# Neighbourhood attention: key rows trimmed to the rows the query bands can reach, in scores, softmax, probability turns and value products

A Trainium2 kernel in raw Bass, reviewed for correctness before it was run.

## The reference

~~~python
import jax, jax.numpy as jnp
from jax import lax
import numpy as np
D_MODEL = 1024
BATCH = 1
SEQ = 2048
DEPTH = 1
HEAD_DIM = 64
NA_HEADS = 8
SWA_HEADS = 8
SWA_KV_HEADS = 2
A_WIDTH = NA_HEADS * HEAD_DIM
B_WIDTH = SWA_HEADS * HEAD_DIM
B_KV_WIDTH = SWA_KV_HEADS * HEAD_DIM
MIX_WIDTH = A_WIDTH + B_WIDTH
IN_WIDTH = 3 * A_WIDTH + B_WIDTH + 2 * B_KV_WIDTH
GRID_W = 64
NA_ROWS_MAX = 8
NA_COLS = 16
NA_QROWS = 2
NA_QCOLS = 16
NA_HCOLS = NA_COLS + NA_QCOLS
SWA_WINDOW = 128
SWA_BLOCK = 128
ROPE_THETA = 500000.0
ROPE_DIM = HEAD_DIM // 4
D_FF = -(-8 * D_MODEL // (3 * 256)) * 256
RMS_EPS = 1e-6
NEG_INF = -1e30
kernel_name = "hybrid_natten_swa_sink_encoder_block"
def rmsnorm(x, g):
    xf = x.astype(jnp.float32)
    y = xf * lax.rsqrt(jnp.mean(xf * xf, axis=-1, keepdims=True) + RMS_EPS)
    return (y * g.astype(jnp.float32)).astype(x.dtype)
def partial_rope(x, pos):
    inv_freq = ROPE_THETA ** (-jnp.arange(0, ROPE_DIM, 2, dtype=jnp.float32) / ROPE_DIM)
    ang = pos.astype(jnp.float32)[:, None] * inv_freq[None, :]
    cos = jnp.cos(ang)[None, :, None, :]
    sin = jnp.sin(ang)[None, :, None, :]
    xr = x[..., :ROPE_DIM].astype(jnp.float32)
    x1, x2 = xr[..., : ROPE_DIM // 2], xr[..., ROPE_DIM // 2:]
    rot = jnp.concatenate([x1 * cos - x2 * sin, x2 * cos + x1 * sin], axis=-1)
    return jnp.concatenate([rot.astype(x.dtype), x[..., ROPE_DIM:]], axis=-1)
def _axis_windows(n, k, q_blk, halo):
    nb = n // q_blk
    q_pos = np.arange(n).reshape(nb, q_blk)
    start = np.clip(q_pos - k // 2, 0, n - k)
    h0 = np.clip(q_pos[:, 0] - k // 2, 0, n - halo)
    k_pos = h0[:, None] + np.arange(halo)[None, :]
    ok = (k_pos[:, None, :] >= start[:, :, None]) & (k_pos[:, None, :] < start[:, :, None] + k)
    off = k_pos[:, None, :] - q_pos[:, :, None]
    return q_pos, k_pos, ok, off
def neighbourhood_attention(q, k, v, rpb):
    b, s, h, d = q.shape
    rows = s // GRID_W
    kr = min(NA_ROWS_MAX, rows)
    hr = min(kr + NA_QROWS, rows)
    _, r_keys, r_ok, r_off = _axis_windows(rows, kr, NA_QROWS, hr)
    _, c_keys, c_ok, c_off = _axis_windows(GRID_W, NA_COLS, NA_QCOLS, NA_HCOLS)
    rb, cb = rows // NA_QROWS, GRID_W // NA_QCOLS
    nq, nk = NA_QROWS * NA_QCOLS, hr * NA_HCOLS
    key_idx = (r_keys[:, None, :, None] * GRID_W + c_keys[None, :, None, :]).astype(np.int32)
    key_idx = key_idx.reshape(-1)
    kb = jnp.take(k, key_idx, axis=1).reshape(b, rb, cb, nk, h, d)
    vb = jnp.take(v, key_idx, axis=1).reshape(b, rb, cb, nk, h, d)
    qb = q.reshape(b, rb, NA_QROWS, cb, NA_QCOLS, h, d).transpose(0, 1, 3, 2, 4, 5, 6)
    qb = qb.reshape(b, rb, cb, nq, h, d)
    mask = (r_ok[:, None, :, None, :, None] & c_ok[None, :, None, :, None, :]).reshape(rb, cb, nq, nk)
    r_idx = np.clip(r_off + NA_ROWS_MAX - 1, 0, 2 * NA_ROWS_MAX - 2).astype(np.int32)
    c_idx = np.clip(c_off + NA_COLS - 1, 0, 2 * NA_COLS - 2).astype(np.int32)
    bias = rpb[:, r_idx[:, None, :, None, :, None], c_idx[None, :, None, :, None, :]]
    bias = bias.reshape(h, rb, cb, nq, nk).transpose(1, 2, 0, 3, 4).astype(jnp.float32)
    scale = HEAD_DIM ** -0.5
    logits = jnp.einsum('bnmqhd,bnmkhd->bnmhqk', qb, kb).astype(jnp.float32) * scale + bias
    logits = jnp.where(mask[:, :, None], logits, NEG_INF)
    p = jax.nn.softmax(logits, axis=-1).astype(vb.dtype)
    o = jnp.einsum('bnmhqk,bnmkhd->bnmqhd', p, vb)
    o = o.reshape(b, rb, cb, NA_QROWS, NA_QCOLS, h, d).transpose(0, 1, 3, 2, 4, 5, 6)
    return o.reshape(b, s, h, d)
def windowed_gqa_sink(q, k, v, sink):
    b, s, hq, d = q.shape
    hkv = k.shape[2]
    g = hq // hkv
    nb = s // SWA_BLOCK
    qb = q.reshape(b, nb, SWA_BLOCK, hkv, g, d)
    def band(t):
        tp = jnp.pad(t, ((0, 0), (SWA_BLOCK, SWA_BLOCK), (0, 0), (0, 0)))
        tp = tp.reshape(b, nb + 2, SWA_BLOCK, hkv, d)
        return jnp.concatenate([tp[:, :-2], tp[:, 1:-1], tp[:, 2:]], axis=2)
    kb, vb = band(k), band(v)
    q_pos = np.arange(nb)[:, None] * SWA_BLOCK + np.arange(SWA_BLOCK)[None, :]
    k_pos = (np.arange(nb)[:, None] - 1) * SWA_BLOCK + np.arange(3 * SWA_BLOCK)[None, :]
    mask = ((np.abs(q_pos[:, :, None] - k_pos[:, None, :]) <= SWA_WINDOW)
            & (k_pos[:, None, :] >= 0) & (k_pos[:, None, :] < s))
    scale = HEAD_DIM ** -0.5
    logits = jnp.einsum('bnqkgd,bnjkd->bnkgqj', qb, kb).astype(jnp.float32) * scale
    logits = jnp.where(mask[None, :, None, None], logits, NEG_INF)
    sk = sink.astype(jnp.float32).reshape(hkv, g)[None, None, :, :, None, None]
    m = jnp.maximum(jnp.max(logits, axis=-1, keepdims=True), sk)
    p = jnp.exp(logits - m)
    denom = jnp.sum(p, axis=-1, keepdims=True) + jnp.exp(sk - m)
    p = (p / denom).astype(vb.dtype)
    o = jnp.einsum('bnkgqj,bnjkd->bnqkgd', p, vb)
    return o.reshape(b, s, hq, d)
def setup_inputs(seed: int = 0) -> dict:
    key = jax.random.key(seed)
    ks = jax.random.split(key, 14)
    f32 = jnp.float32
    def nrm(k, shape, scale):
        return jax.random.normal(k, shape, f32) * scale
    def gain(k, shape):
        return 1.0 + 0.05 * jax.random.normal(k, shape, f32)
    return {
        "x": jax.random.normal(ks[0], (BATCH, SEQ, D_MODEL), f32),
        "g_norm_mix": gain(ks[1], (DEPTH, D_MODEL)),
        "w_in": nrm(ks[2], (DEPTH, D_MODEL, IN_WIDTH), D_MODEL ** -0.5),
        "na_rpb": nrm(ks[3], (DEPTH, NA_HEADS, 2 * NA_ROWS_MAX - 1, 2 * NA_COLS - 1), 0.2),
        "swa_sink": nrm(ks[4], (DEPTH, SWA_HEADS), 0.5),
        "g_out_na": gain(ks[5], (DEPTH, A_WIDTH)),
        "g_out_swa": gain(ks[6], (DEPTH, B_WIDTH)),
        "w_out": nrm(ks[7], (DEPTH, MIX_WIDTH, D_MODEL), MIX_WIDTH ** -0.5),
        "g_norm_ffn": gain(ks[8], (DEPTH, D_MODEL)),
        "w_gate": nrm(ks[9], (DEPTH, D_MODEL, D_FF), D_MODEL ** -0.5),
        "w_up": nrm(ks[10], (DEPTH, D_MODEL, D_FF), D_MODEL ** -0.5),
        "w_down": nrm(ks[11], (DEPTH, D_FF, D_MODEL), D_FF ** -0.5),
        "g_final": gain(ks[12], (D_MODEL,)),
    }
def reference(x, g_norm_mix, w_in, na_rpb, swa_sink, g_out_na, g_out_swa, w_out,
              g_norm_ffn, w_gate, w_up, w_down, g_final):
    b, s, _ = x.shape
    pos = jnp.arange(s, dtype=jnp.int32)
    split_at = [A_WIDTH, 2 * A_WIDTH, 3 * A_WIDTH, 3 * A_WIDTH + B_WIDTH,
                3 * A_WIDTH + B_WIDTH + B_KV_WIDTH]
    for l in range(DEPTH):
        h = rmsnorm(x, g_norm_mix[l])
        proj = h @ w_in[l]
        qa, ka, va, qb, kb, vb = jnp.split(proj, split_at, axis=-1)
        qa = qa.reshape(b, s, NA_HEADS, HEAD_DIM)
        ka = ka.reshape(b, s, NA_HEADS, HEAD_DIM)
        va = va.reshape(b, s, NA_HEADS, HEAD_DIM)
        qb = partial_rope(qb.reshape(b, s, SWA_HEADS, HEAD_DIM), pos)
        kb = partial_rope(kb.reshape(b, s, SWA_KV_HEADS, HEAD_DIM), pos)
        vb = vb.reshape(b, s, SWA_KV_HEADS, HEAD_DIM)
        oa = neighbourhood_attention(qa, ka, va, na_rpb[l]).reshape(b, s, A_WIDTH)
        ob = windowed_gqa_sink(qb, kb, vb, swa_sink[l]).reshape(b, s, B_WIDTH)
        o = jnp.concatenate([rmsnorm(oa, g_out_na[l]), rmsnorm(ob, g_out_swa[l])], axis=-1)
        x = x + o @ w_out[l]
        h = rmsnorm(x, g_norm_ffn[l])
        x = x + (jax.nn.silu(h @ w_gate[l]) * (h @ w_up[l])) @ w_down[l]
    return rmsnorm(x, g_final)
_drawn_inputs = setup_inputs
def setup_inputs(seed=0):
    import zlib
    import numpy as np
    out = dict(_drawn_inputs(seed))
    spreads = {}
    factors = {'swa_sink': 8.0}
    for name, (base, spread) in spreads.items():
        noise = np.random.default_rng([zlib.crc32(name.encode()), seed]).standard_normal(out[name].shape)
        drawn = base * np.exp(spread * noise) if base else spread * noise
        out[name] = __import__('jax').numpy.asarray(drawn.astype(out[name].dtype))
    for name, factor in factors.items():
        out[name] = (out[name] * factor).astype(out[name].dtype)
    return out
~~~

## The kernel before

This version passed the check below.

Parts that the change does not touch are left out, as marked.

~~~python
from contextlib import ExitStack
import numpy as np
import concourse.bass as bass
from concourse import mybir
ALU = mybir.AluOpType
ACT = mybir.ActivationFunctionType
F32 = mybir.dt.float32
F32R = mybir.dt.float32r
P = 128
BANK = 512
D = 1024
S = 2048
HD = 64
GW = 64
NAH, SWH, SWKV = 8, 8, 2
AW = NAH * HD
KT = D // P
NT = S // P
HS = S // 2
HT = NT // 2
FF = 2816
EPS = 1e-6
SCALE = HD ** -0.5
HEADS = 2 * NAH + SWH + SWKV
ROPE = HD // 4
HALF = ROPE // 2
MASKED = 1e30
ROWS_REL, COLS_REL = 16, 48
BIAS_COLS = 1280
PAD_R, PAD_C = 23, 63
def project_phase(nc, x, g_mix, w_in, rpb, cos2, sin2, ident_in, zeros_in, qk_dram,
                  v_near_dram, v_win_dram, pad_dram, rel_dram, near_mask_in, near_pool):
    with ExitStack() as ctx:
        def sb(name, shape, dt=F32):
            return ctx.enter_context(nc.sbuf_tensor(name, shape, dt))
        def sem(name):
            return nc.alloc_semaphore(name)
        XS, RAW = 3, 4
# ... lines 39 to 58 left out
        mm = ctx.enter_context(nc.psum_tensor("proj_psum", [P, 4, BANK], F32))
        tp = ctx.enter_context(nc.psum_tensor("turn_psum", [P, 2, 2 * BANK], F32))
# ... lines 61 to 84 left out
        AHEAD = 6
        QK_STEPS = 32
        STEPS = QK_STEPS + 3 * NT
# ... lines 88 to 121 left out
        def store_v(eng, t, second_row, sems):
            for w in range(4):
                c0 = key_col(w)
                at = (2 * (t % 2) + second_row) * 32
                eng.dma_start(v_near_dram[t // 2, w, at:at + 32, :],
                              tok[second_row * GW + c0:second_row * GW + c0 + 32, t % 2, 0:AW]).then_inc(sems[t % 2], 16)
        @block.sync
        def _(sp):
# ... lines 130 to 139 left out
            for m in range(QK_STEPS):
                p, tb, g = m // 16, m // 4 % 4, m % 4
                r0, cols = p * AW + g * P, slice(tb * BANK, (tb + 1) * BANK)
                sp.wait_ge(res_lo, m + 1)
                for part, stage in enumerate((out_hi, out_lo)):
                    src = stage[:, m % 2, :].bitcast(F32)
                    sp.dma_start(qk_dram[part, r0:r0 + P, cols], src) \
                        .then_inc(stored[m % 2], 16)
                if m == 15:
# ... lines 149 to 152 left out
            for t in range(3 * NT):
                p, tt = 2 + t // NT, t % NT
                rows = slice(tt * P, (tt + 1) * P)
                m = QK_STEPS + t - NT
                if p == 2:
# ... lines 158 to 160 left out
                if p == 4:
                    sp.wait_ge(tok_done, t + 1)
                    sp.dma_start(v_win_dram[rows, :], tok[:, t % 2, P:2 * P]) \
                        .then_inc(v_stored[t % 2], 16)
                if t == NT:
# ... lines 166 to 175 left out
                for part, stage in enumerate((out_hi, out_lo)):
                    src = stage[:, m % 2, :].bitcast(F32)
                    if p == 3:
                        sp.dma_start(qk_dram[part, 8 * P:12 * P, rows].rearrange("(g p) s -> p g s", p=P),
                                     src.rearrange("p (g s) -> p g s", g=4)).then_inc(stored[m % 2], 16)
                    else:
                        sp.dma_start(qk_dram[part, 12 * P:13 * P, rows], src[:, 0:P]).then_inc(stored[m % 2], 16)
            for i in range(2):
                sp.wait_ge(stored[i], 16 * (QK_STEPS + 2 * NT))
# ... lines 185 to 214 left out
        def _(act):
# ... lines 216 to 223 left out
            def turn_hi(t):
                act.wait_ge(turned, t + 1)
                nc.scalar.copy(hT_hi[:, :, t * P:(t + 1) * P],
                               tp[:, t % 2, :].rearrange("p (k s) -> p k s", k=KT)).then_inc(h_hi_done, 1)
            def root(n, spare):
                act.wait_ge(x_in[n % XS], 16 * (n // XS + 1))
# ... lines 230 to 243 left out
            def turn_tok_hi(t):
                m, w = QK_STEPS + t - NT, 4 * P if t < 2 * NT else P
                act.wait_ge(tok_turned, t - NT + 1)
                act.wait_ge(stored[m % 2], 32 * (m // 2))
                nc.scalar.copy(out_hi[:, m % 2, 0:w], tp[:, t % 2, 0:w]).then_inc(res_hi, 1)
            stage_spare = out_hi[:].bitcast(F32).rearrange("p a b -> p (a b)")
            for n in range(AHEAD):
# ... lines 251 to 275 left out
        def _(dve):
            def turn_lo(t):
                dve.wait_ge(h_hi_done, t + 1)
                nc.vector.tensor_tensor(hT_lo[:, :, t * P:(t + 1) * P],
                                        tp[:, t % 2, :].rearrange("p (k s) -> p k s", k=KT),
                                        hT_hi[:, :, t * P:(t + 1) * P], ALU.subtract).then_inc(h_lo_done, 1)
            def normed_tile(n):
# ... lines 283 to 316 left out
            def turn_tok_lo(t):
                m, w = QK_STEPS + t - NT, 4 * P if t < 2 * NT else P
                dve.wait_ge(res_hi, m + 1)
                nc.vector.tensor_tensor(out_lo[:, m % 2, 0:w], tp[:, t % 2, 0:w], out_hi[:, m % 2, 0:w],
                                        ALU.subtract).then_inc(res_lo, 1)
            nc.vector.memset(inv[:, NT - 1:NT], 1.0).then_inc(ones_set, 1)
# ... lines 323 to 350 left out
        def _(pe):
            def turn_tile(n):
# ... lines 353 to 355 left out
                for k in range(KT):
                    last = pe.transpose(tp[:, n % 2, k * P:(k + 1) * P], xn[:, k * P:(k + 1) * P], ident[:])
                last.then_inc(turned, 1)
            def turn_tok(t):
                pe.wait_ge(roped, t - NT + 1)
                if t - NT >= 2:
                    pe.wait_ge(res_lo, QK_STEPS + t - NT - 1)
                for g in range(4 if t < 2 * NT else 1):
                    last = pe.transpose(tp[:, t % 2, g * P:(g + 1) * P], tok[:, t % 2, g * P:(g + 1) * P], ident[:])
                last.then_inc(tok_turned, 1)
            pe.wait_ge(const_in, 32)
            for n in range(AHEAD - 1):
                turn_tile(n)
            for m in range(QK_STEPS):
                p, tb, g = m // 16, m // 4 % 4, m % 4
                cols, toks = slice(g * P, (g + 1) * P), slice(tb * BANK, (tb + 1) * BANK)
                pe.wait_ge(w_lo_done, 4 * p + g + 1)
                pe.wait_ge(h_lo_done, min(4 * tb + 4, NT) if p == 0 else NT)
                if m >= 4:
                    pe.wait_ge(res_lo, m - 3)
                for k in range(KT):
                    pe.matmul(mm[:, m % 4, :], w_hi[:, k, cols], hT_hi[:, k, toks], start=(k == 0), stop=False)
                    pe.matmul(mm[:, m % 4, :], w_hi[:, k, cols], hT_lo[:, k, toks], start=False, stop=False)
                    last = pe.matmul(mm[:, m % 4, :], w_lo[:, k, cols], hT_hi[:, k, toks], start=False,
                                     stop=(k == KT - 1))
                    if k % 2 and k < KT - 1 and m == QK_STEPS - 1:
                        last.then_inc(panel_read, 1)
                last.then_inc(proj_done, 1)
                if m + AHEAD - 1 < NT:
                    turn_tile(m + AHEAD - 1)
            for t in range(3 * NT):
                m, p = QK_STEPS + t, 2 + t // NT
                w, toks = BANK if p < 4 else 2 * P, slice(t % NT * P, (t % NT + 1) * P)
                if t < 4:
                    pe.wait_ge(res_lo, m - 3)
                else:
                    pe.wait_ge(tok_done, t - 3)
                for k in range(KT):
                    pe.wait_ge(w_lo_done, 8 + 4 * (p - 2) + (k // 2 if p < 4 else k // 4) + 1)
                    pe.matmul(mm[:, m % 4, 0:w], hT_hi[:, k, toks], w_hi[:, k, 0:w], start=(k == 0), stop=False)
                    pe.matmul(mm[:, m % 4, 0:w], hT_hi[:, k, toks], w_lo[:, k, 0:w], start=False, stop=False)
                    last = pe.matmul(mm[:, m % 4, 0:w], hT_lo[:, k, toks], w_hi[:, k, 0:w], start=False,
                                     stop=(k == KT - 1))
                    if k % 2 and k < KT - 1 and t % NT == NT - 1:
                        last.then_inc(panel_read, 1)
                last.then_inc(proj_done, 1)
                if t > NT:
                    turn_tok(t - 1)
            turn_tok(3 * NT - 1)
class Tiles:
    def __init__(self, near):
        self.near = near
        self.unit = 256 if near else 128
        self.portions = [(0, 1), (1, 3), (3, 5), (5, 8)] if near else [(0, 2), (2, 6), (6, 10), (10, 16)]
    def chunks(self, t):
        if self.near:
            return key_rows(t // 4)[1] // 4
        return 2 if t in (0, NT - 1) else 3
    def new_portions(self, t):
        def last(t):
            end = sum(key_rows(t // 4)) // 4 if self.near else min(t + 2, NT)
            return next(i for i, (lo, hi) in enumerate(self.portions) if end <= hi)
        return range(0 if t == 0 else last(t - 1) + 1, last(t) + 1)
    def keys(self, ap, t):
        if self.near:
            (r0, rows), c0 = key_rows(t // 4), key_col(t % 4)
            return ap.rearrange("p (r c) -> p r c", c=GW)[:, r0:r0 + rows, c0:c0 + 32]
        k0 = max(t - 1, 0) * P
        return ap[:, k0:k0 + self.chunks(t) * P]
    def value_chunk(self, t, j):
        if self.near:
            return (key_rows(t // 4)[0] // 4 + j) * 4 + t % 4
        return max(t - 1, 0) + j
    def score_cols(self, t):
        n = self.chunks(t) * P
        if self.near:
            return 0, 0, n
        if t == 0:
            return 1 + P, 1 + P, 2 + 3 * P
        return (1, 0, 1 + n) if t == NT - 1 else (1, 1, 2 + n)
def attention_phase(nc, qk_dram, v_near_dram, v_win_dram, rel_dram, win_mask_in, sink_in, ident_in,
                    o_dram, near_pool, w_pool, w_out, g_na, g_swa):
    NEAR, WIN = Tiles(True), Tiles(False)
    ROUNDS, NEAR_ROUNDS, UNITS = 8, 4, 2 * NT
    TURN_LAG, PV_LAG, NORM_LAG = 5, 7, 2
    OUT_LAG = PV_LAG + 1
    SC_BUFS, SN_BUFS, PT_BANKS, PT_BUFS, O_BANKS = 4, 8, 2, 4, 2
    W = 3 * P + 2
    ROW_KINDS = ((0, 12, 4, 1), (384, 16, 0, 3), (896, 12, 0, 4))
    with ExitStack() as ctx:
        def sb(n, shape, dt=F32):
            return ctx.enter_context(nc.sbuf_tensor(f"att_{n}", shape, dt))
        def sem(n):
            return nc.alloc_semaphore(f"att_{n}")
        q_st = sb("q_stack", [P, 2, S], F32R)
        k_st = sb("k_stack", [P, 2, 2, S], F32R)
        v_sb = sb("values", [P, 32, P])
        ident = sb("ident", [P, P])
        sn = sb("neg_scores", [P, SN_BUFS, BANK])
        pr = sb("probs", [P, SN_BUFS, BANK])
        pt = sb("probs_turned", [P, PT_BUFS, 4 * P])
        o_st = sb("o_stage", [P, 2, BANK])
        negmax = sb("negmax", [P, SN_BUFS])
        total = sb("total", [P, SN_BUFS])
        rtotal = sb("rtotal", [P, SN_BUFS])
        win_mask = sb("win_mask", [P, 3 * P])
        sinks = sb("sinks", [P, SWH])
        w_raw = sb("w_out_raw", [P, 2, D])
        gcol = sb("g_out", [P, KT])
        rel, mask, bias = near_pool
        sc = ctx.enter_context(nc.psum_tensor("att_scores", [P, 4, BANK], F32))
        tp = ctx.enter_context(nc.psum_tensor("att_turned", [P, 2, BANK], F32))
        op = ctx.enter_context(nc.psum_tensor("att_out", [P, 2, BANK], F32))
        q_in = [sem(f"q_in{b}") for b in range(4)]
        k_in = [sem(f"k_in{b}") for b in range(4)]
        v_in = [sem(f"v_in{b}") for b in range(4)]
        ident_arrived, win_in, rel_in = sem("ident_in"), sem("win_in"), sem("rel_in")
        bias_made, sinks_negated = sem("bias_made"), sem("sinks_negated")
        w_in, gains_in = [sem(f"w_out_in{i}") for i in range(2)], sem("gains_in")
        w_scaled, w_hi_done, w_lo_done = sem("w_scaled"), sem("w_hi_done"), sem("w_lo_done")
        scored, shifted, exped = sem("scored"), sem("shifted"), sem("exped")
        sink_set, may_shift = sem("sink_set"), sem("may_shift")
        summed, probs_done = sem("summed"), sem("probs_done")
        p_turned, pt_copied = sem("p_turned"), sem("pt_copied")
        pv_done, o_copied = sem("pv_done"), sem("o_copied")
        o_stored = [sem(f"o_stored{i}") for i in range(2)]
        def stream(eng, stages):
            deepest = max(lag for lag, _ in stages)
            def step(kind, next_kind, r, s, first=False, last=False):
                for lag, stage in stages:
                    u = s - lag
                    if (first and u < 0) or (last and u >= UNITS):
# ... lines 488 to 504 left out
        def _(sp):
            heads = qk_dram.rearrange("l (h d) s -> l d h s", d=HD)
            def load_q(kind, r, b):
                qs = slice(b * BANK, (b + 1) * BANK)
                pair = bass.ds(2 * r, 2) if kind.near else bass.ds(2 * NAH - NEAR_ROUNDS + r, 2, SWH // SWKV)
                for part in range(2):
                    sp.dma_start(f32(q_st[part * HD:(part + 1) * HD, :, qs]), heads[part, :, pair, qs]) \
                        .then_inc(q_in[b], 16)
            def load_k(kind, r, b):
                lo, hi = kind.portions[b]
                ks = slice(lo * kind.unit, hi * kind.unit)
                pair = bass.ds(NAH + 2 * r, 2) if kind.near else slice(2 * NAH + SWH, HEADS)
                for part in range(2):
                    for twice in range(2):
                        sp.dma_start(f32(k_st[twice * HD:(twice + 1) * HD, :, part, ks]), heads[part, :, pair, ks]) \
                            .then_inc(k_in[b], 16)
            def load_v(kind, r, b):
                lo, hi = kind.portions[b]
                if kind.near:
                    sp.dma_start(v_sb[:, 4 * lo:4 * hi, :],
                                 v_near_dram[lo:hi, :, :, bass.ds(r * P, P)].rearrange("g w p f -> p (g w) f")) \
                        .then_inc(v_in[b], 16)
                else:
                    sp.dma_start(v_sb[:, lo:hi, :], v_win_dram[lo * P:hi * P, :].rearrange("(c p) f -> p c f", p=P)) \
                        .then_inc(v_in[b], 16)
            def load_rel(r):
# ... lines 531 to 535 left out
            def advance(kind, r):
                load_keys = kind.near or isinstance(r, int)
                for b in range(4):
                    sp.wait_ge(scored, UNITS * r + 8 * (b + 1))
                    load_q(kind, r + 1, b)
                    if load_keys:
                        load_k(kind, r + 1, b)
                        sp.wait_ge(pv_done, PT_BUFS // 2 + NT * r + 4 * (b + 1))
                        load_v(kind, r + 1, b)
                    store(r, b)
# ... lines 546 to 570 left out
        def _(pool):
            def make_bias(r):
                pool.wait_ge(rel_in, 16 * r + 16)
                for kind, (at, rows, j0, freed) in enumerate(ROW_KINDS):
                    pool.wait_ge(shifted, UNITS * r + 8 * freed)
                    for e in range(2):
                        for ck, c0 in enumerate((16, 8, 0)):
                            out = bias[:, e, ck, at:at + rows * 32].rearrange("p (r c) -> p r c", c=32)
                            m = mask[:, ck, at:at + rows * 32].rearrange("p (r c) -> p r c", c=32)
                            b = rel[:, e, :].rearrange("p (j c) -> p j c", c=COLS_REL)[:, j0:j0 + rows, c0:c0 + 32]
                            last = nc.gpsimd.tensor_tensor(out, m, b, ALU.subtract)
                    last.then_inc(bias_made, 1)
            def load_w(k):
                if k < 4:
                    pool.dma_start(w_raw[:, k % 2, :], w_out[k * P:(k + 1) * P, :]).then_inc(w_in[k % 2], 32)
                    return
                for e in range(2):
                    r0 = AW + (k - 4 + 4 * e) * HD
                    pool.dma_start(w_raw[e * HD:(e + 1) * HD, k % 2, :], w_out[r0:r0 + HD, :]) \
                        .then_inc(w_in[k % 2], 16)
            pool.sem_inc(rel_in, 16)
            with pool.Fori(0, NEAR_ROUNDS) as r:
                make_bias(r)
            with nc.allow_non_contiguous_dma(reason="gains, one for each partition"):
                pool.dma_start(gcol[:, 0:4], g_na.rearrange("a (k p) -> p (a k)", p=P)).then_inc(gains_in, 16)
                for e in range(2):
                    pool.dma_start(gcol[e * HD:(e + 1) * HD, 4:8],
                                   g_swa[:, e * 4 * HD:(e + 1) * 4 * HD].rearrange("a (k p) -> p (a k)", p=HD)) \
                        .then_inc(gains_in, 16)
            load_w(0)
            load_w(1)
            pool.wait_ge(gains_in, 48)
            pool.wait_ge(shifted, UNITS * (NEAR_ROUNDS + 1))
            for k in range(KT):
                raw, w_hi, w_lo = w_raw[:, k % 2, :], w_pool[:, k, :], w_pool[:, KT + k, :]
                pool.wait_ge(w_in[k % 2], 32 * (k // 2 + 1))
                nc.gpsimd.tensor_scalar(raw, raw, gcol[:, k:k + 1], None, ALU.mult).then_inc(w_scaled, 1)
                pool.wait_ge(w_scaled, k + 1)
                nc.gpsimd.tensor_copy(w_hi, raw).then_inc(w_hi_done, 1)
                pool.wait_ge(w_hi_done, k + 1)
                nc.gpsimd.tensor_tensor(w_lo, raw, w_hi, ALU.subtract).then_inc(w_lo_done, 1)
                if k + 2 < KT:
                    pool.wait_ge(w_lo_done, k + 1)
                    load_w(k + 2)
        @block.scalar
        def _(act):
            def exp(kind, r, u):
                i, t = u % SN_BUFS, u // 2
                _, lo, hi = kind.score_cols(t)
                act.wait_ge(shifted, UNITS * (r + 1) + u + 1)
                act.wait_ge(p_turned, UNITS * r + u + 1)
                nc.scalar.activation(pr[:, i, lo:hi], sn[:, i, lo:hi], ACT.Exp, bias=negmax[:, i:i + 1],
                                     scale=-1.0, accum_out=total[:, i:i + 1]).then_inc(exped, 1)
            def copy_turned(kind, r, u):
                n = kind.chunks(u // 2) * P
                act.wait_ge(p_turned, SN_BUFS + UNITS * r + u + 1)
                act.wait_ge(pv_done, PT_BUFS // 2 + NT * r + u // 2 - 1)
                nc.scalar.copy(pt[:, u % PT_BUFS, 0:n], tp[:, u % 2, 0:n]).then_inc(pt_copied, 1)
            stream(act, [(TURN_LAG, copy_turned), (0, exp)])
        @block.vector
        def _(dve):
            def shift(kind, r, u):
                e, i, t = u % 2, u % SN_BUFS, u // 2
                n = kind.chunks(t) * P
                c0, _, _ = kind.score_cols(t)
                dve.wait_ge(exped, UNITS * r + u + 1)
                if kind.near:
                    if u % 8 == 0 and t // 4 != 2:
                        dve.wait_ge(bias_made, 3 * r + {0: 1, 1: 2, 3: 3}[t // 4])
                    b, cb = t // 4, t % 4
                    at, ck = {0: 0, 1: 384, 2: 384, 3: 896}[b], {0: 0, 1: 1, 2: 1, 3: 2}[cb]
                    add, start = bias[:, e, ck, at:at + n], 3.0e38
                else:
                    if isinstance(r, int) and r == NEAR_ROUNDS and u == 0:
                        dve.wait_ge(win_in, 32)
                        nc.vector.tensor_scalar(sinks[:], sinks[:], -1.0, None, ALU.mult).then_inc(sinks_negated, 1)
                        dve.wait_ge(sinks_negated, 1)
                    if u < SN_BUFS:
                        dve.sem_inc(may_shift, 1)
                        nc.vector.tensor_copy(sn[:, i, 0:W:W - 1],
                                              sinks[:, bass.ds(r - NEAR_ROUNDS + 4 * e, 1)].broadcast_to([P, 2])) \
                            .then_inc(sink_set, 1)
                        dve.wait_ge(sink_set, SN_BUFS * (r - NEAR_ROUNDS) + u + 1)
                    add, start = win_mask[:, c0 - 1:c0 - 1 + n], sn[:, i, 0:1]
                dve.wait_ge(scored, UNITS * r + u + 1)
                dve.sem_inc(may_shift, 1)
                nc.vector.tensor_tensor_reduce(sn[:, i, c0:c0 + n], sc[:, u % SC_BUFS, 0:n], add, 1.0, start,
                                               ALU.add, ALU.min, negmax[:, i:i + 1]).then_inc(shifted, 1)
            def invert(kind, r, u):
                i = u % SN_BUFS
                dve.wait_ge(exped, SN_BUFS + UNITS * r + u + 1)
                nc.vector.reciprocal(rtotal[:, i:i + 1], total[:, i:i + 1]).then_inc(summed, 1)
            def normalise(kind, r, u):
                i, t = u % SN_BUFS, u // 2
                n = kind.chunks(t) * P
                c0, _, _ = kind.score_cols(t)
                dve.wait_ge(summed, UNITS * r + u + 1)
                nc.vector.tensor_scalar(pr[:, i, c0:c0 + n], pr[:, i, c0:c0 + n], rtotal[:, i:i + 1], None,
                                        ALU.mult).then_inc(probs_done, 1)
            def results(kind, r, u):
                if u % 8 != 7:
                    return
                b = u // 8
                dve.wait_ge(pv_done, PT_BUFS // 2 + NT * r + 4 * (b + 1))
                dve.wait_ge(o_stored[b % 2], 16 * (2 * r + b // 2 + 1))
                dst, src = o_st[:, b % 2, :], op[:, b % 2, :]
                if kind.near:
                    dst = dst.rearrange("p (r t c) -> p r t c", t=4, c=16)
                    src = src.rearrange("p (t r c) -> p r t c", t=4, c=16)
                nc.vector.tensor_copy(dst, src).then_inc(o_copied, 1)
            dve.sem_inc(exped, SN_BUFS)
            dve.sem_inc(shifted, UNITS)
            dve.sem_inc(o_copied, O_BANKS)
            for i in range(2):
                dve.sem_inc(o_stored[i], 16)
            stream(dve, [(NORM_LAG, invert), (0, shift), (NORM_LAG, normalise), (OUT_LAG, results)])
        @block.tensor
        def _(pe):
            def score(kind, r, u):
                e, t = u % 2, u // 2
                b, n = t // 4, kind.chunks(t) * P
                if e == 0:
                    if t % 4 == 0:
                        pe.wait_ge(q_in[b], 32 * (r + 1))
                    for i in kind.new_portions(t):
                        pe.wait_ge(k_in[i], 64 * (r + 1) if kind.near else 64 * (NEAR_ROUNDS + 1))
                pe.wait_ge(shifted, UNITS * (r + 1) - SC_BUFS + u + 1)
                q, out = q_st[:, e, t * P:(t + 1) * P], sc[:, u % SC_BUFS, 0:n]
                pe.matmul(out, q, kind.keys(k_st[:, e, 0, :], t), start=True, stop=False)
                pe.matmul(out, q, kind.keys(k_st[:, e, 1, :], t), start=False, stop=True).then_inc(scored, 1)
            def turn(kind, r, u):
                i, t = u % SN_BUFS, u // 2
                c0, _, _ = kind.score_cols(t)
                if u == 0 and isinstance(r, int) and r == 0:
                    pe.wait_ge(ident_arrived, 16)
                pe.wait_ge(probs_done, UNITS * r + u + 1)
                pe.wait_ge(pt_copied, UNITS * r + u + 1)
                for j in range(kind.chunks(t)):
                    last = pe.transpose(tp[:, u % 2, j * P:(j + 1) * P], pr[:, i, c0 + j * P:c0 + (j + 1) * P],
                                        ident[:])
                last.then_inc(p_turned, 1)
            def values(kind, r, u):
                if u % 2 == 0:
                    return
                t = u // 2
                b, n = t // 4, kind.chunks(t)
                for i in kind.new_portions(t):
                    pe.wait_ge(v_in[i], 16 * (r + 1) if kind.near else 16 * (NEAR_ROUNDS + 1))
                pe.wait_ge(pt_copied, PT_BANKS + UNITS * r + u + 1)
                if t % 4 == 0:
                    pe.wait_ge(o_copied, 4 * r + b + 1)
                for j in range(n):
                    v = v_sb[:, kind.value_chunk(t, j), :]
                    for e in range(2):
                        h = slice(e * HD, (e + 1) * HD)
                        last = pe.matmul(op[h, b % 2, t % 4 * P:(t % 4 + 1) * P], v[:, h],
                                         pt[:, (u - 1 + e) % PT_BUFS, j * P:(j + 1) * P],
                                         start=(j == 0), stop=(j == n - 1))
                last.then_inc(pv_done, 1)
            pe.sem_inc(p_turned, SN_BUFS)
            pe.sem_inc(pt_copied, PT_BANKS)
            pe.sem_inc(pv_done, PT_BUFS // 2)
            stream(pe, [(0, score), (TURN_LAG, turn), (PV_LAG, values)])
PAIRS = FF // P // 2
SEVEN = 7
BANK_OF = (0, 1, 0, 2, 0, 2, 0)
class FeedMap:
    RING, GATE, ACTS, A12, DOWN_RAW, DOWN_SUMS, UP = 0, 28672, 36864, 51200, 53248, 61440, 67584
    TOP, SUMS, RAW = 211968, 203776, 187392
    TURNS = 7
    def __init__(self, nc):
        self.nc = nc
        self.h = [self.at(f"ff_h{o}", self.RAW - 16384 * (o + 1), [P, 2, 4 * BANK], F32R) for o in range(SEVEN)]
        self.raw = self.at("ff_raw", self.RAW, [P, 2, KT, 2 * P])
        self.sums = self.at("ff_sums", self.SUMS, [P, 2, 2, 4, P])
        self.ring = self.at("ff_ring", self.RING, [P, self.TURNS, 2, 4, P], F32R)
        self.gate = self.at("ff_gate", self.GATE, [P, 4, BANK])
        self.acts = self.at("ff_acts", self.ACTS, [P, 4, SEVEN, P])
        self.a12 = self.at("ff_a12", self.A12, [P, BANK])
        self.down_raw = self.at("ff_down_raw", self.DOWN_RAW, [P, 2, D])
        self.up = self.at("ff_up", self.UP, [P, 2, 4, P])
        self.down_sums = self.at("ff_down_sums", self.DOWN_SUMS, [P, 3, BANK])
        homes = [self.RAW - 12288 * (o + 1) for o in range(SEVEN)] + [21760]
        self.d = [self.at(f"ff_d{i}", off, [P, 2, 3, BANK], F32R) for i, off in enumerate(homes)]
        self.gfin = self.at("ff_g_final", homes[4], [P, D])
        self.squares = self.at("ff_squares", homes[4] + 4096, [P, D])
        self.a = [self.at(f"ff_a{i}", off, [P, 2, 3, SEVEN, P], F32R) for i, off in ((0, self.RAW), (1, self.RING))]
        self.x1 = [self.at(f"ff_x1_{p}", 34048 + 8192 * i, [P, 2, D]) for p, i in enumerate((3, 5, 6, 7, 4, 2, 0, 1))]
        self.stats = [self.at(f"ff_{n}", 21504 + 64 * i, [P, NT]) for i, n in enumerate(("ssq", "mean", "inv", "rstd"))]
    def at(self, name, offset, shape, dt=F32):
        with ExitStack() as early:
            if offset:
                early.enter_context(self.nc.sbuf_tensor(f"{name}_before", [P, offset // 4], F32))
            return early.enter_context(self.nc.sbuf_tensor(name, shape, dt))
def mix_phase(nc, x, w_pool, g_ffn, w_gate, w_up, ident_in, ones_in, o_dram, x1_dram, h_dram, ff):
    with ExitStack() as ctx:
        def sb(name, shape, dt=F32):
            return ctx.enter_context(nc.sbuf_tensor(f"mix_{name}", shape, dt))
        def sem(name):
            return nc.alloc_semaphore(f"mix_{name}")
        w_hi, w_lo = w_pool[:, 0:KT], w_pool[:, KT:2 * KT]
        ot = sb("o_raw", [P, 2, KT, P])
        o_hi, o_lo = (sb(n, [P, 2, KT, P], F32R) for n in ("o_hi", "o_lo"))
        sq = sb("squares", [P, KT, P])
        sqs = sb("squares_summed", [P, 2, P])
        xn = sb("x_normed", [P, D])
        x_stage = sb("x_stage", [P, 2, D])
        hs = sb("h_stage", [P, SEVEN, BANK])
        gffn = sb("g_ffn", [P, D])
        ident = sb("ident", [P, P])
        ones = sb("ones", [P, 2])
        oms, oinv, orms = (sb(n, [P, NT, 2]) for n in ("o_mean", "o_inv", "o_rms"))
        ssq, msq, inv, rstd = (sb(n, [P, NT]) for n in ("ssq", "mean", "inv", "rstd"))
        mm = ctx.enter_context(nc.psum_tensor("mix_mm", [P, 4, BANK], F32))
        tp = ctx.enter_context(nc.psum_tensor("mix_turn", [P, 2 * BANK], F32))
        st = ctx.enter_context(nc.psum_tensor("mix_stat", [P, BANK], F32))
# ... lines 787 to 800 left out
        FIRST_H = HT + 2
# ... lines 802 to 852 left out
        def _(act):
# ... lines 854 to 871 left out
            def turn_copy(t):
                act.wait_ge(turned, t + 1)
                if t % 2 == 0:
                    if t >= 2:
                        act.wait_ge(h_stored, 16 * (t // 2))
                    nc.scalar.copy(hs[:, 0:2], tp[:].rearrange("p (o c) -> p o c", o=2)).then_inc(copied, 1)
                else:
                    nc.scalar.copy(hs[:, 5], tp[:, BANK:2 * BANK]).then_inc(copied, 1)
            def h_hi(o):
                act.wait_ge(h_in[o], 16)
# ... lines 882 to 899 left out
        def _(dve):
# ... lines 901 to 935 left out
            def sums(t):
# ... lines 937 to 939 left out
                dve.wait_ge(copied, t + 1)
                nc.vector.tensor_tensor(hs[:, 3], tp[:, 0:BANK], hs[:, 0], ALU.subtract).then_inc(summed, 1)
                nc.vector.tensor_tensor(hs[:, 4], hs[:, 5], tp[:, 0:BANK], ALU.subtract).then_inc(summed, 1)
                dve.wait_ge(summed, n + 1)
                nc.vector.tensor_tensor(hs[:, 2], hs[:, 5], hs[:, 3], ALU.subtract).then_inc(summed, 1)
# ... lines 945 to 970 left out
        def _(pe):
# ... lines 972 to 978 left out
            def turn(t):
# ... lines 980 to 983 left out
                for k in range(KT):
                    last = pe.transpose(tp[:, k * P:(k + 1) * P], xn[:, k * P:(k + 1) * P], ident[:])
                last.then_inc(turned, 1)
            def product(t, i):
# ... lines 988 to 1012 left out
USE = (0, 1, 3, 2, 5, 4, 6)
SEAT = tuple(USE.index(o) for o in range(SEVEN))
SLOT = ((0, 0), (4, 1), (1, 0), (3, 0), (6, 1), (2, 0), (5, 0))
ROWS = 8
CHUNKS = ((0, 2), (2, 5), (5, 8), (8, 11))
LAST = ROWS * len(CHUNKS) - 1
# ... lines 1019 to 1021 left out
def feed_phase(nc, w_gate, w_up, w_down, g_final, x1_dram, h_dram, act_dram, down_dram, ff, out):
    STEPS, TURNS = 2 * PAIRS, ff.TURNS
    PER = 2 * SEVEN
    WEIGHTS = PER * STEPS
    COUNT = down_counts()
    GROUPS = ((0, 2), (2, 5), (5, 7))
    FINAL = ROWS * (len(CHUNKS) - 1)
    H_FREED_BEFORE = (0, 1, 2, 2, 3, 4, 5)
    with ExitStack() as ctx:
        def sem(name):
            return nc.alloc_semaphore(f"ff_{name}")
        ps = ctx.enter_context(nc.psum_tensor("ff_psum", [P, 8, BANK], F32))
# ... lines 1034 to 1246 left out
        FIRST_SPLITS = {4: ("d", 0), 6: ("d", 1), 8: ("d", 2), 9: ("a", 0), 10: ("a", 1), 11: ("d", 3), 12: ("d", 4),
# ... lines 1248 to 1589 left out
def neighbour_masks():
    out = np.zeros((P, 3, 1280), np.float32)
    for ck, cb in enumerate((0, 1, 3)):
        at = 0
        for band in (0, 1, 3):
            row0, rows = key_rows(band)
            qr, qc = np.arange(P) // 16 + 8 * band, np.arange(P) % 16 + 16 * cb
            kr, kc = row0 + np.arange(rows), key_col(cb) + np.arange(32)
            r0, c0 = np.clip(qr - 4, 0, S // GW - 8), np.clip(qc - 8, 0, GW - 16)
            rok = (kr >= r0[:, None]) & (kr < r0[:, None] + 8)
            cok = (kc >= c0[:, None]) & (kc < c0[:, None] + 16)
            ok = rok[:, :, None] & cok[:, None, :]
            out[:, ck, at:at + rows * 32] = np.where(ok, 0.0, MASKED).reshape(P, -1)
            at += rows * 32
    return out
def key_rows(band):
    return (0, 12) if band == 0 else (8 * band - 4, 16 if band < 3 else 12)
def key_col(cb):
    return min(max(16 * cb - 8, 0), GW - 32)
def window_mask():
    q, k = np.arange(P)[:, None], np.arange(3 * P)[None, :] - P
    return np.where(np.abs(q - k) <= 128, 0.0, MASKED).astype(np.float32)
def kernel(x, g_norm_mix, w_in, na_rpb, swa_sink, g_out_na, g_out_swa, w_out, g_norm_ffn, w_gate,
# ... lines 1613 to 1628 left out
    aps = {k: nc.dram_tensor(f"in_{k}", v.shape, F32, kind="ExternalInput").ap() for k, v in given.items()}
    out = nc.dram_tensor("out_0", (S, D), F32, kind="ExternalOutput").ap()
# ... lines 1631 to 1633 left out
def program(nc, a, out):
    qk_dram = nc.dram_tensor("qk_scratch", (2, HEADS * HD, S), F32).ap()
    v_near_dram = nc.dram_tensor("v_near_scratch", (S // GW // 4, 4, P, AW), F32).ap()
    v_win_dram = nc.dram_tensor("v_window_scratch", (S, SWKV * HD), F32).ap()
    pad_dram = nc.dram_tensor("pad_scratch", (NAH, PAD_R, PAD_C), F32).ap()
    rel_dram = nc.dram_tensor("rel_scratch", (NAH, P, ROWS_REL * COLS_REL), F32).ap()
    o_dram = nc.dram_tensor("o_scratch", (D, S), F32).ap()
    x1_dram = nc.dram_tensor("x1_scratch", (S, D), F32).ap()
    h_dram = nc.dram_tensor("ffn_in_scratch", (2, SEVEN, P, 4, BANK), F32).ap()
    act_dram = nc.dram_tensor("acts_scratch", (2, PAIRS, P, 4 * SEVEN * P), F32).ap()
    down_dram = nc.dram_tensor("down_scratch", (SEVEN, PAIRS, P, BANK), F32).ap()
    pools = ExitStack()
    with ExitStack() as early:
        near_pool = [early.enter_context(nc.sbuf_tensor(n, shape, F32)) for n, shape in (
# ... lines 1648 to 1653 left out
    w_pool = pools.enter_context(nc.sbuf_tensor("w_pool", [P, 2 * KT, D], F32R))
# ... lines 1655 to 1665 left out
~~~

## The change

Each near tile serves 8 query rows, whose 8-row windows together reach 11 key rows in the first band, 15 in the middle bands and 12 in the last, while the kernel worked on 12, 16 and 12. The change adds `width` and `chunk_rows`, so that the score matmul, shift, exponential, normalisation, turn and value product skip the fully masked last row. The last 128-key chunk shrinks to 96 keys where a row is dropped. Loads, bias layout and the sliding-window heads stay as they were.

~~~diff
--- before.py
+++ after.py
@@ -410,25 +410,32 @@
     def chunks(self, t):
         if self.near:
             return key_rows(t // 4)[1] // 4
         return 2 if t in (0, NT - 1) else 3
+    def width(self, t):
+        if self.near:
+            return 32 * min(11 if t // 4 == 0 else 15, key_rows(t // 4)[1])
+        return self.chunks(t) * P
+    def chunk_rows(self, t, j):
+        return min(P, self.width(t) - j * P)
     def new_portions(self, t):
         def last(t):
             end = sum(key_rows(t // 4)) // 4 if self.near else min(t + 2, NT)
             return next(i for i, (lo, hi) in enumerate(self.portions) if end <= hi)
         return range(0 if t == 0 else last(t - 1) + 1, last(t) + 1)
     def keys(self, ap, t):
         if self.near:
-            (r0, rows), c0 = key_rows(t // 4), key_col(t % 4)
+            (r0, _), c0 = key_rows(t // 4), key_col(t % 4)
+            rows = self.width(t) // 32
             return ap.rearrange("p (r c) -> p r c", c=GW)[:, r0:r0 + rows, c0:c0 + 32]
         k0 = max(t - 1, 0) * P
         return ap[:, k0:k0 + self.chunks(t) * P]
     def value_chunk(self, t, j):
         if self.near:
             return (key_rows(t // 4)[0] // 4 + j) * 4 + t % 4
         return max(t - 1, 0) + j
     def score_cols(self, t):
-        n = self.chunks(t) * P
+        n = self.width(t)
         if self.near:
             return 0, 0, n
         if t == 0:
             return 1 + P, 1 + P, 2 + 3 * P
@@ -630,9 +637,9 @@
         @block.vector
         def _(dve):
             def shift(kind, r, u):
                 e, i, t = u % 2, u % SN_BUFS, u // 2
-                n = kind.chunks(t) * P
+                n = kind.width(t)
                 c0, _, _ = kind.score_cols(t)
                 dve.wait_ge(exped, UNITS * r + u + 1)
                 if kind.near:
                     if u % 8 == 0 and t // 4 != 2:
@@ -661,9 +668,9 @@
                 dve.wait_ge(exped, SN_BUFS + UNITS * r + u + 1)
                 nc.vector.reciprocal(rtotal[:, i:i + 1], total[:, i:i + 1]).then_inc(summed, 1)
             def normalise(kind, r, u):
                 i, t = u % SN_BUFS, u // 2
-                n = kind.chunks(t) * P
+                n = kind.width(t)
                 c0, _, _ = kind.score_cols(t)
                 dve.wait_ge(summed, UNITS * r + u + 1)
                 nc.vector.tensor_scalar(pr[:, i, c0:c0 + n], pr[:, i, c0:c0 + n], rtotal[:, i:i + 1], None,
                                         ALU.mult).then_inc(probs_done, 1)
@@ -687,9 +694,9 @@
         @block.tensor
         def _(pe):
             def score(kind, r, u):
                 e, t = u % 2, u // 2
-                b, n = t // 4, kind.chunks(t) * P
+                b, n = t // 4, kind.width(t)
                 if e == 0:
                     if t % 4 == 0:
                         pe.wait_ge(q_in[b], 32 * (r + 1))
                     for i in kind.new_portions(t):
@@ -705,9 +712,10 @@
                     pe.wait_ge(ident_arrived, 16)
                 pe.wait_ge(probs_done, UNITS * r + u + 1)
                 pe.wait_ge(pt_copied, UNITS * r + u + 1)
                 for j in range(kind.chunks(t)):
-                    last = pe.transpose(tp[:, u % 2, j * P:(j + 1) * P], pr[:, i, c0 + j * P:c0 + (j + 1) * P],
+                    rows = kind.chunk_rows(t, j)
+                    last = pe.transpose(tp[0:rows, u % 2, j * P:(j + 1) * P], pr[:, i, c0 + j * P:c0 + j * P + rows],
                                         ident[:])
                 last.then_inc(p_turned, 1)
             def values(kind, r, u):
                 if u % 2 == 0:
@@ -719,13 +727,14 @@
                 pe.wait_ge(pt_copied, PT_BANKS + UNITS * r + u + 1)
                 if t % 4 == 0:
                     pe.wait_ge(o_copied, 4 * r + b + 1)
                 for j in range(n):
-                    v = v_sb[:, kind.value_chunk(t, j), :]
+                    rows = kind.chunk_rows(t, j)
+                    v = v_sb[0:rows, kind.value_chunk(t, j), :]
                     for e in range(2):
                         h = slice(e * HD, (e + 1) * HD)
                         last = pe.matmul(op[h, b % 2, t % 4 * P:(t % 4 + 1) * P], v[:, h],
-                                         pt[:, (u - 1 + e) % PT_BUFS, j * P:(j + 1) * P],
+                                         pt[0:rows, (u - 1 + e) % PT_BUFS, j * P:(j + 1) * P],
                                          start=(j == 0), stop=(j == n - 1))
                 last.then_inc(pv_done, 1)
             pe.sem_inc(p_turned, SN_BUFS)
             pe.sem_inc(pt_copied, PT_BANKS)
~~~

## The check

The check is the build for the chip, then a run in the instruction-level simulator with its race detector on. The run must end, and the outputs must be finite and agree with the reference within bounds. The ways it can end:

A. it passes
B. a data race: two accesses to the same memory (SBUF, PSUM or DRAM) that nothing orders, a PSUM bank conflict among them
C. a semaphore race: a wait that different increments can meet, or an increment or clear that is not ordered with a wait and can change what the wait sees
D. deadlock or hang: instructions wait on each other for ever, whether the build finds the cycle, the simulator stops, or the run times out
E. NaN or inf turns up in an output or on the way
F. wrong values: finite, but they differ from the reference by more than the check allows
G. a read of memory that was never written or still holds another tile's data, or an access out of bounds
H. the build refuses the kernel: no space, an operand or instruction that the hardware rules do not allow, or a check of the builder such as low-precision accumulation
I. the chip stops the program with an error

## The review, before the run

**Which rows may be dropped.** Windows start at `np.clip(qr - 4, 0, S // GW - 8)` and span 8 rows.
- Band 0 (query rows 0–7) starts at 0–3 and ends at row 10, so it needs 11 rows.
- Band 1 covers rows 4–18 and band 2 covers 12–26, so each needs 15 rows from `r0` 4 and 12.
- Band 3 covers 20–31, and `min(15, 12)` keeps all 12.

The dropped row carried `MASKED` for every query and contributed exp = 0. Totals, minima and outputs do not change.

**Shapes through the pipeline.** `width` is 352, 480, 480, 384.
- `keys` takes `width // 32` rows of 32 columns, which matches `sc[:, u % SC_BUFS, 0:n]`; 480 fits one bank.
- `bias[:, e, ck, at:at + n]` is row-major, so a shorter `n` drops only the last row; `at` is unchanged.
- `exp` uses `score_cols`, now 0 to `width`. `normalise` uses the same `n`.
- The last turned chunk reads `pr` up to 256 + 96 = 352 or 384 + 96 = 480. No column of `pr` or `sn` beyond what was written is read.

**Chunk alignment with values.** Each value chunk holds four key rows of 32 columns on its partitions. `v_sb[0:rows, ...]` with 96 rows therefore takes the first three key rows, the same keys as the turned probabilities. Contraction is over 96 on both operands, from partition 0. Output `op[h, ...]` and its start/stop flags are unchanged.

**Transpose legality.** The input is [128, 96], the identity [128, 128] and the output `tp[0:96, ...]` [96, 128]. These shapes agree, and the output starts at partition 0 and covers three whole quadrants.

**Least trusted place: `copy_turned`.** It still copies `tp[:, u % 2, 0:n]` with `n = kind.chunks(u // 2) * P`, on all 128 partitions. For bands 0–2 the turn no longer writes partitions 96–127 of the last chunk: columns 256:384 in band 0, 384:512 in bands 1 and 2. In round 0 the copy reads whatever those words already held.
- The project phase's PSUM tensors are `proj_psum` (4 banks) and `turn_psum` (2 × 2 banks), which is all eight banks.
- `turn_tile` writes all eight 128-column blocks on 128 partitions for both `n % 2`. The projection matmuls fill all four `mm` banks at full width and height. Wherever `att_turned` sits, the stale words are written and finite.
- By the Trainium skill's PSUM page, a matmul's `first_mm` clears status bits and leaves data alone. Several transposes per bank were already read together before this change.
- The stale words land in `pt` partitions 96–127, and `values` reads only `pt[0:rows, ...]`. They reach no output. When a later tile has a full chunk there, turn and copy overwrite those words first.

The remaining risk is a checker that follows tensor identity rather than memory in raw code. Nothing in the code suggests one.

**Ordering.** No wait or increment changed.
- Turn still waits `pt_copied` (seeded with 2) at `UNITS * r + u + 1`, so the copy of unit u−2 has left that bank.
- The copy waits `p_turned` at `SN_BUFS + UNITS * r + u + 1`, after this unit's turn, and waits `pv_done` before it reuses `pt`.
- Each unit still increments `scored`, `shifted`, `exped`, `probs_done` and `p_turned` once, on an instruction that still exists. `values` still increments `pv_done` once per tile.
- Key, value and bias loads cover supersets of what is read, so their reuse guards still hold.

**Window heads.** `width` returns `chunks(t) * P` and `chunk_rows` returns 128. Sink columns and `score_cols` give the old numbers.

**Numerics.** Only zero terms were removed.

Chances: A 89%, B 1%, C 0.5%, D 0.5%, E 2%, F 1.5%, G 3.5%, H 1.5%, I 0.5%.
Forecast: A

## The result

The version read memory that it had not written, or went out of bounds.

~~~text
RuntimeError: Attempt to read data for psum tensor att_turned (id: 4) accessed memory that's potentially conflicting with
  - turn_psum (line 60, 
~~~

## The repair

A later version passed the same check. Against the failing version:

~~~diff
--- before.py
+++ after.py
@@ -479,18 +479,19 @@
         ident_arrived, win_in, rel_in = sem("ident_in"), sem("win_in"), sem("rel_in")
         bias_made, sinks_negated = sem("bias_made"), sem("sinks_negated")
         w_in, gains_in = [sem(f"w_out_in{i}") for i in range(2)], sem("gains_in")
         w_scaled, w_hi_done, w_lo_done = sem("w_scaled"), sem("w_hi_done"), sem("w_lo_done")
         scored, shifted, exped = sem("scored"), sem("shifted"), sem("exped")
         sink_set, may_shift = sem("sink_set"), sem("may_shift")
         summed, probs_done = sem("summed"), sem("probs_done")
         p_turned, pt_copied = sem("p_turned"), sem("pt_copied")
         pv_done, o_copied = sem("pv_done"), sem("o_copied")
+        turns_cleared = sem("turns_cleared")
         o_stored = [sem(f"o_stored{i}") for i in range(2)]
         def stream(eng, stages):
             deepest = max(lag for lag, _ in stages)
             def step(kind, next_kind, r, s, first=False, last=False):
                 for lag, stage in stages:
                     u = s - lag
                     if (first and u < 0) or (last and u >= UNITS):
                         continue
                     stage(kind if u < UNITS else next_kind, r + u // UNITS, u % UNITS)
@@ -679,18 +680,19 @@
                     return
                 b = u // 8
                 dve.wait_ge(pv_done, PT_BUFS // 2 + NT * r + 4 * (b + 1))
                 dve.wait_ge(o_stored[b % 2], 16 * (2 * r + b // 2 + 1))
                 dst, src = o_st[:, b % 2, :], op[:, b % 2, :]
                 if kind.near:
                     dst = dst.rearrange("p (r t c) -> p r t c", t=4, c=16)
                     src = src.rearrange("p (t r c) -> p r t c", t=4, c=16)
                 nc.vector.tensor_copy(dst, src).then_inc(o_copied, 1)
+            nc.vector.memset(tp[:], 0.0).then_inc(turns_cleared, 1)
             dve.sem_inc(exped, SN_BUFS)
             dve.sem_inc(shifted, UNITS)
             dve.sem_inc(o_copied, O_BANKS)
             for i in range(2):
                 dve.sem_inc(o_stored[i], 16)
             stream(dve, [(NORM_LAG, invert), (0, shift), (NORM_LAG, normalise), (OUT_LAG, results)])
         @block.tensor
         def _(pe):
             def score(kind, r, u):
@@ -704,18 +706,19 @@
                 pe.wait_ge(shifted, UNITS * (r + 1) - SC_BUFS + u + 1)
                 q, out = q_st[:, e, t * P:(t + 1) * P], sc[:, u % SC_BUFS, 0:n]
                 pe.matmul(out, q, kind.keys(k_st[:, e, 0, :], t), start=True, stop=False)
                 pe.matmul(out, q, kind.keys(k_st[:, e, 1, :], t), start=False, stop=True).then_inc(scored, 1)
             def turn(kind, r, u):
                 i, t = u % SN_BUFS, u // 2
                 c0, _, _ = kind.score_cols(t)
                 if u == 0 and isinstance(r, int) and r == 0:
                     pe.wait_ge(ident_arrived, 16)
+                    pe.wait_ge(turns_cleared, 1)
                 pe.wait_ge(probs_done, UNITS * r + u + 1)
                 pe.wait_ge(pt_copied, UNITS * r + u + 1)
                 for j in range(kind.chunks(t)):
                     rows = kind.chunk_rows(t, j)
                     last = pe.transpose(tp[0:rows, u % 2, j * P:(j + 1) * P], pr[:, i, c0 + j * P:c0 + j * P + rows],
                                         ident[:])
                 last.then_inc(p_turned, 1)
             def values(kind, r, u):
                 if u % 2 == 0:
~~~

## Which parts matter

Each of these was run through the same check:

- only the part of the repair at lines 488 to 488 (from `o_stored = [sem(f"o_stored{i}") for i in range(2)]`) of the failing version: read memory that it had not written, or went out of bounds, as before
- the repair without its part at lines 688 to 688 (from `dve.sem_inc(exped, SN_BUFS)`) of the failing version: deadlocked ("DeadlockException: Deadlock detected! / simulate(): machine quiescent with 11 timeline(s) still parked — deadlock: /   core 0 I-23360: parked on SemWait { wait: SyncWait { sync_type: semaphore, id: 123, ant_name: Some("att_scored"), wait_mode: sem_ge_reg, wait_value: None, wait_reg: Some("SP_tmp_4469") }, receive_overhead_ns: 0 }")
- the repair without its part at lines 713 to 713 (from `pe.wait_ge(probs_done, UNITS * r + u + 1)`) of the failing version: passed the check

## Why

**The fault.** The turn and the copy after it no longer cover the same bytes of `tp`. The change narrowed the turn's output to `tp[0:rows, u % 2, j * P:(j + 1) * P]`. It left `copy_turned` with `n = kind.chunks(u // 2) * P` and the source `tp[:, u % 2, 0:n]`, which is all 128 partitions.

**The arithmetic.** Take unit 0 of round 0.
- The tile is t = 0, in band 0, so `chunks` is 12 // 4 = 3 and `width` is 32 * 11 = 352.
- `chunk_rows(0, 2)` is min(128, 352 − 256) = 96, so the turn writes partitions 0–95 of columns 256:384.
- The copy reads columns 0:384 on partitions 0–127.

Partitions 96–127 of columns 256:384 have not been written by anything in the attention phase at that point. Bands 1 and 2 leave the same hole in columns 384:512, since 480 − 384 is 96. Before the change every chunk had 128 rows, so every copied byte had been turned first.

**The message.** `att_turned` is a new tensor over PSUM that the project phase used as `turn_psum`. Allocated in code order, four banks of `att_scores` come first, as four banks of `proj_psum` did. `att_turned` then falls on the first two banks of `turn_psum`. The unwritten words still belong to that earlier tensor, and the simulator refuses the read: "Attempt to read data for psum tensor att_turned (id: 4) accessed memory that's potentially conflicting with". The wait on `p_turned` orders the copy after the turn correctly, so ordering is not at fault.

**The repair.** The working line is `nc.vector.memset(tp[:], 0.0).then_inc(turns_cleared, 1)`. It writes both banks of `tp` on every partition, under the name `att_turned`, ahead of the Vector engine's `stream`. Every byte that the copy reads then belongs to this tensor.

**What the part runs say.**
- The semaphore line alone, at 488, fails as before. It only supplies a name.
- Without the memset the kernel deadlocks. In code order the tensor engine meets `pe.wait_ge(turns_cleared, 1)` in its first `turn`. The only increment was the removed memset, so nothing can release it. With `TURN_LAG` 5 it has issued the scores of units 0 to 5, so `scored` stands at 6 at most. The sync engine's `sp.wait_ge(scored, UNITS * r + 8 * (b + 1))` needs 8 in its first trip. That agrees with the parked wait on `att_scored`, though other lines of that engine are left out.
- Without the wait on `turns_cleared` the check passes. The first turn already waits for `probs_done`, which comes from `normalise`, a Vector instruction behind the memset in the same queue. The added wait is an explicit guard that the check does not need.

**Cure or silence.** The memset makes the read defined but changes no result. `values` reads only `pt[0:rows, ...]`, so the 32 extra partitions of the last chunk are copied and never used. A narrower repair would copy the last chunk separately, on `chunk_rows` partitions only (not run).

**Not settled.** The message is cut off and names no instruction. That unit 0's copy is the one refused comes from the count above.

## On a chip

By the code it would do no harm: the stale words go only to partitions of `pt` that `values` never reads for that chunk, and the copy moves nothing between partitions. The Trainium skill's PSUM page says that PSUM data simply persist until something overwrites them, so the copy would pick up old contents and raise no fault that the page names. No chip run is shown.

## The review in hindsight

The review named `copy_turned`, the exact partitions and columns, and the two project-phase tensors of which one lies underneath. It also showed rightly that the stale words reach no output.

The step that went wrong is "The remaining risk is a checker that follows tensor identity rather than memory in raw code. Nothing in the code suggests one." It took written and finite memory as enough to make the read legal. The check also asks whose data the bytes hold, and case G covers a read of another tile's data. The code showed that no instruction on `att_turned` had written those bytes: the turn writes `tp[0:rows, ...]`, the copy reads `tp[:, ...]`, and `tp` is newly allocated in `attention_phase`. Read with the wording of case G, that pointed to G, which got only 3.5%.

A smaller gap lies in "When a later tile has a full chunk there, turn and copy overwrite those words first." It is true as a condition, but no tile has a full chunk in columns 384:512. Bands 1 and 2 turn only 96 rows there, and bands 0 and 3 and the window tiles have at most three chunks. Those words stay stale in every near round, not just in round 0.

## What to carry to other kernels

When a change narrows a write, compare it with each later read of the same buffer, partition range as well as columns, and narrow the read or initialise the remainder. The check can refuse a read of PSUM bytes that still belong to an earlier tensor, as it did here, even when they are finite and the value is never used. If a memset is the remedy, see what orders it before the first real write: here the check also passed with the existing semaphore chain alone, and a wait whose only increment was taken out hung the kernel.
